# A change to a kernel

A Trainium2 kernel in Tile for eight cores. Each change is traced through the code before it is run; then its result is given, and at the end why.

## The inputs

From the reference program:

~~~python
D_MODEL = 1024
BATCH = 1
SEQ = 1024
DEPTH = 1
D_RNN = D_MODEL
RG_HEADS = 4
RG_BLOCK = D_RNN // RG_HEADS
RG_C = 8.0
CONV4_WIDTH = 4
D_CONV = D_MODEL
CONV3_WIDTH = 3
D_FF = ((8 * D_MODEL + 3 * 256 - 1) // (3 * 256)) * 256
PLE_DIM = 256
EPS = 1e-6
IN_SPLITS = (D_RNN, D_RNN, D_CONV, D_CONV, D_CONV, D_MODEL, D_MODEL)
W_IN = sum(IN_SPLITS)
IN_OFFSETS = tuple(int(v) for v in np.cumsum(IN_SPLITS)[:-1])
kernel_name = "hybrid_rglru_shortconv_block"
_drawn_inputs = setup_float32
def setup_float32(seed: int = 0) -> dict:
    key = jax.random.key(0)
    ks = jax.random.split(key, 20)
    def nrm(k, shape, fan_in):
        return jax.random.normal(k, shape, jnp.float32) * (fan_in ** -0.5)
    def gain(k, shape):
        return 1.0 + 0.05 * jax.random.normal(k, shape, jnp.float32)
    def bias(k, shape):
        return 0.02 * jax.random.normal(k, shape, jnp.float32)
    x = jax.random.normal(ks[0], (BATCH, SEQ, D_MODEL), jnp.float32)
    p = jax.random.normal(ks[1], (DEPTH, BATCH, SEQ, PLE_DIM), jnp.float32)
    g_mix = gain(ks[2], (DEPTH, D_MODEL))
    w_in = nrm(ks[3], (DEPTH, D_MODEL, W_IN), D_MODEL)
    conv4_w = nrm(ks[4], (DEPTH, CONV4_WIDTH, D_RNN), CONV4_WIDTH)
    conv4_b = bias(ks[5], (DEPTH, D_RNN))
    w_rg_r = nrm(ks[6], (DEPTH, RG_HEADS, RG_BLOCK, RG_BLOCK), RG_BLOCK)
    b_rg_r = bias(ks[7], (DEPTH, RG_HEADS, RG_BLOCK))
    w_rg_i = nrm(ks[8], (DEPTH, RG_HEADS, RG_BLOCK, RG_BLOCK), RG_BLOCK)
    b_rg_i = bias(ks[9], (DEPTH, RG_HEADS, RG_BLOCK))
    a_c = jax.random.uniform(ks[10], (DEPTH, D_RNN), jnp.float32, minval=0.9, maxval=0.999)
    a0 = a_c ** (1.0 / RG_C)
    lru_lambda = jnp.log(a0) - jnp.log1p(-a0)
    conv3_w = nrm(ks[11], (DEPTH, CONV3_WIDTH, D_CONV), CONV3_WIDTH)
    w_out = nrm(ks[12], (DEPTH, D_MODEL, D_MODEL), D_MODEL)
    g_ffn = gain(ks[13], (DEPTH, D_MODEL))
    w_gate_up = nrm(ks[14], (DEPTH, D_MODEL, 2 * D_FF), D_MODEL)
    w_down = nrm(ks[15], (DEPTH, D_FF, D_MODEL), D_FF)
    g_ple = gain(ks[16], (DEPTH, D_MODEL))
    w_ple_gate = nrm(ks[17], (DEPTH, D_MODEL, D_MODEL), D_MODEL)
    w_ple = nrm(ks[18], (DEPTH, PLE_DIM, D_MODEL), PLE_DIM)
    g_final = gain(ks[19], (D_MODEL,))
    return {"x": x, "p": p, "g_mix": g_mix, "w_in": w_in, "conv4_w": conv4_w,
            "conv4_b": conv4_b, "w_rg_r": w_rg_r, "b_rg_r": b_rg_r, "w_rg_i": w_rg_i,
            "b_rg_i": b_rg_i, "lru_lambda": lru_lambda, "conv3_w": conv3_w, "w_out": w_out,
            "g_ffn": g_ffn, "w_gate_up": w_gate_up, "w_down": w_down, "g_ple": g_ple,
            "w_ple_gate": w_ple_gate, "w_ple": w_ple, "g_final": g_final}
def setup_float32(seed=0):
    import zlib
    import numpy as np
    out = dict(_drawn_inputs(seed))
    spreads = {}
    factors = {'b_rg_r': 62.554, 'b_rg_i': 38.711, 'g_ple': 7.587}
    for name, (base, spread) in spreads.items():
        noise = np.random.default_rng([zlib.crc32(name.encode()), seed]).standard_normal(out[name].shape)
        drawn = base * np.exp(spread * noise) if base else spread * noise
        out[name] = __import__('jax').numpy.asarray(drawn.astype(out[name].dtype))
    for name, factor in factors.items():
        out[name] = (out[name] * factor).astype(out[name].dtype)
    return out
def setup_inputs():
    return {k: jnp.asarray(v).astype(jnp.bfloat16) for k, v in setup_float32(0).items()}
~~~

## The kernel

This version passes the check below. Lines that stand in the diff are not repeated here, as marked.

~~~python
from contextlib import ExitStack
from concourse import mybir, bass
from concourse.masks import make_identity
from concourse.libnrt import PhysicalAddress, get_dma_mask_from_physical, logical_to_physical_core_id
from concourse.replica_groups import get_hbm_peer
BF = mybir.dt.bfloat16
F32 = mybir.dt.float32
ALU = mybir.AluOpType
ACT = mybir.ActivationFunctionType
ET = mybir.EngineType
EPS = 1e-6
GROUPS = [list(range(8))]
HALF = 512
TOK = 64
FFH = 1408
CHUNKS = ((0, 512), (512, 512), (1024, 384))
def input_shard_spec():
    own = ("core_a", "core_b", "hbm")
    return {
        "w_rg_r": (None, None, None, "hbm"),
        "w_rg_i": (None, None, None, "hbm"),
        "b_rg_r": (None, ("core_a", "core_b"), "hbm"),
        "b_rg_i": (None, ("core_a", "core_b"), "hbm"),
        "lru_lambda": (None, own),
        "conv3_w": (None, None, own),
        "conv4_w": (None, None, own),
        "conv4_b": (None, own),
    }
def kernel(tc, ins, outs):
    nc = tc.nc
    pe, act, dve, pool, sp = nc.tensor, nc.scalar, nc.vector, nc.gpsimd, nc.sync
    pid = sp.partition_id()
    oth = (pid // 2) * 2 + (pid + 1) % 2
    with ExitStack() as es:
        cpool = es.enter_context(tc.sbuf_pool(name="const", bufs=1))
        wpool = es.enter_context(tc.sbuf_pool(name="wts", bufs=1))
        spool = es.enter_context(tc.sbuf_pool(name="stream", bufs=2))
        psum = es.enter_context(tc.psum_pool(name="psum", bufs=1))
        es.enter_context(tc.manual_schedule(engines={ET.PE, ET.Activation, ET.SP, ET.DVE, ET.Pool}))
        def mm_tile(name):
# ... lines 41 to 46 stand in the diff
        dve.memset(rowsA[:], 0.0)
        rowsC = cpool.tile([16, 128], BF, name="rowsC")
        dve.memset(rowsC[:], 0.0)
        expo = cpool.tile([128, 2], F32, name="expo")
        dve.memset(expo[:], -0.5)
        mone = cpool.tile([128, 1], F32, name="mone")
# ... lines 53 to 60 stand in the diff
        p1 = ppool.enter_context(tc.sbuf_pool(name="p1", bufs=1))
        queue = []
        def ld(out, in_, limit=896 * 1024):
            q = sp.dma_start(out=out, in_=in_)
            ahead = 0
            for other, size in reversed(queue):
                if ahead + size > limit:
                    tc.add_manual_dep(
                        q.ins, other.ins.name,
                        mybir.DependencyInfo(mybir.DependencyClass.Sync, mybir.DependencyReason.DATA),
                        reason="bound the loads in flight")
                    break
                ahead += size
            size = 2
            for n in out.shape:
                size *= n
            queue.append((q, size))
        x_ap = ins["x"][0]
        xraw = {}
        def load_x(tt):
            xraw[tt] = p1.tile([128, 1024], BF, name=f"xraw{tt}", tag="xraw", bufs=4)
            ld(xraw[tt][:], x_ap[tt * 128:(tt + 1) * 128, :])
        load_x(0)
        act.dma_start(out=rowsA[0:8, :], in_=ins["g_mix"][0].rearrange("(k p) -> k p", p=128))
        act.dma_start(out=rowsA[8:9, :], in_=ins["lru_lambda"][:, :])
        for tt in range(1, 4):
            load_x(tt)
        pool.dma_start(out=rowsA[9:13, :], in_=ins["conv4_w"][0])
        pool.dma_start(out=rowsA[13:14, :], in_=ins["conv4_b"][:, :])
        pool.dma_start(out=rowsA[14:17, :], in_=ins["conv3_w"][0])
        pool.dma_start(out=rowsA[17:18, :], in_=ins["b_rg_r"][0])
        pool.dma_start(out=rowsA[18:19, :], in_=ins["b_rg_i"][0])
        win = {}
        w_in = ins["w_in"][0].rearrange("(k p) c -> p k c", p=128)
# ... lines 95 to 107 stand in the diff
        for gi, nm in enumerate(("w_rg_r", "w_rg_i")):
            flat = ins[nm][0].rearrange("h i j -> (h i) j")
            ld(wrg[:, gi, 0, :], flat[bass.ds(pid * 128, 128), :])
# ... lines 111 to 123 stand in the diff
        pr = cpool.tile([128, 256], BF, name="pr")
        for s in range(2):
            ld(pr[s * 64:(s + 1) * 64, :], ins["p"][0, 0][bass.ds(pid * TOK + s * HALF, TOK), :])
        wgu_v = ins["w_gate_up"][0].rearrange("(k p) c -> p k c", p=128)
        for off, ln in CHUNKS:
            for base in (0, FFH, 2 * FFH, 3 * FFH):
                for kh in range(4):
                    sl = slice(kh * 2, kh * 2 + 2)
                    ld(wgu[:, sl, base + off:base + off + ln], wgu_v[:, sl, base + off:base + off + ln])
        gfin = cpool.tile([128, 512], BF, name="gfin")
        for c in range(2):
            ld(gfin[c * 64:(c + 1) * 64, :], ins["g_final"][c * 512:(c + 1) * 512].partition_broadcast(64))
        xbuf = p1.tile([128, 3 + 1024], BF, name="xbuf")
        vbuf = p1.tile([128, 2 + 1024], BF, name="vbuf")
        for t, n in ((xbuf, 3), (vbuf, 2)):
            dve.memset(t[:, 0:n], 0.0)
        hzero = cpool.tile([128, 1], F32, name="hzero")
        dve.memset(hzero[:], 0.0)
        hprev = [hzero[:]]
        def ft(name):
            return p1.tile([128, 512], F32, name=name, tag="f", bufs=5)
        def bt(name):
            return p1.tile([128, 512], BF, name=name, tag="b", bufs=7)
        colsA = cpool.tile([128, 32], F32, name="colsA")
        colsC = cpool.tile([128, 16], F32, name="colsC")
        def columns(rows, cols, n):
            t = tp_tile("tpr", [128, n])
            pe.transpose(t[:], rows[:], ident[0:n, 0:n])
            dve.tensor_copy(cols[:], t[:])
        gmix = lambda k: colsA[:, k:k + 1]
        lam = colsA[:, 8:9]
        w4 = [colsA[:, 9 + i:10 + i] for i in range(4)]
# ... lines 156 to 161 stand in the diff
        l2 = cpool.tile([128, 4], F32, name="l2")
        cc = cpool.tile([128, 2], F32, name="cc")
        def decay():
            act.activation(lt[:, 1:2], lam, ACT.Abs)
            act.activation(lt[:, 2:3], lt[:, 1:2], ACT.Exp, scale=-1.0)
            pool.tensor_scalar(lt[:, 3:4], lt[:, 2:3], 1.0, None, op0=ALU.add)
            act.activation(lt[:, 4:5], lt[:, 3:4], ACT.Ln)
            pool.tensor_scalar(lt[:, 5:6], lt[:, 3:4], -1.0, 1e-30, op0=ALU.add, op1=ALU.max)
            pool.tensor_tensor(lt[:, 6:7], lt[:, 5:6], mone[:], op=ALU.pow)
            pool.tensor_tensor(l2[:, 0:1], lt[:, 4:5], lt[:, 6:7], op=ALU.mult)
            pool.tensor_scalar(l2[:, 1:2], lt[:, 3:4], 1.0, None, op0=ALU.is_equal)
            pool.tensor_tensor(l2[:, 0:1], l2[:, 0:1], l2[:, 1:2], op=ALU.add)
            pool.tensor_tensor(l2[:, 2:3], l2[:, 0:1], lt[:, 2:3], op=ALU.mult)
            pool.tensor_scalar(l2[:, 3:4], lam, -1.0, 0.0, op0=ALU.mult, op1=ALU.max)
# ... lines 176 to 227 stand in the diff
            b = xbuf
            a0 = ft("cva")
            dve.tensor_scalar(a0[:], b[:, lo:lo + 512], w4[0], b4, op0=ALU.mult, op1=ALU.add)
            for j in range(1, 4):
                a1 = ft("cvb") if j < 3 else p1.tile([128, 512], BF, name="xc", tag="xc", bufs=2)
                dve.scalar_tensor_tensor(a1[:], b[:, lo + j:lo + j + 512], w4[j], a0[:], op0=ALU.mult, op1=ALU.add)
                a0 = a1
            return a0
        def entered(buffers, stream, sems=1):
            c = tc.collective(replica_groups=GROUPS, shared_outs=buffers, sems=sems, stream=stream)
            co = c.__enter__()
            return c, co, co.sems
        mTs = {}
        scrap = cpool.tile([128, 1], F32, name="scrap")
        def preload(func):
# ... lines 243 to 251 stand in the diff
            for arm in tc.SwitchCoreId([ET.Pool], n=128):
                peer = get_hbm_peer(arm.pa)
# ... lines 254 to 264 stand in the diff
            s0 = p1.tile([128, 512], F32, name="s0", tag="s0", bufs=1)
            pool.tensor_scalar(s0[:], vbuf[:, lo:lo + 512], w3[0], None, op0=ALU.mult)
            s1 = p1.tile([128, 512], F32, name="s1", tag="s1", bufs=1)
            pool.tensor_scalar(s1[:], vbuf[:, lo + 1:lo + 513], w3[1], None, op0=ALU.mult)
            s2 = p1.tile([128, 512], F32, name="s2", tag="s2", bufs=1)
            pool.tensor_scalar(s2[:], vbuf[:, lo + 2:lo + 514], w3[2], None, op0=ALU.mult)
            pool.tensor_tensor(s2[:], s2[:], s1[:], op=ALU.add)
            pool.tensor_tensor(s2[:], s2[:], s0[:], op=ALU.add)
            hook("X3")
            mT = spool.tile([128, 8, TOK], BF, name="mT")
            cx, co, (rem,) = entered([mT[:]], f"a{h}")
            psY = block(h, "Y")
            G = bt("G")
# ... lines 278 to 285 stand in the diff
                pe.matmul(pr_[:], wrg[:, gi, 0, :], xcw[:], start=True, stop=False)
# ... lines 287 to 292 stand in the diff
            act.activation(a[:], tr[:], ACT.Exp, bias=cc[:, 0:1], scale=cc[:, 0:1])
            th = ft("th")
            act.activation(th[:], tr[:], ACT.Tanh, bias=cc[:, 1:2], scale=cc[:, 1:2])
            ti = bt("ti")
            act.activation(ti[:], pg[1][:], ACT.Tanh, bias=hb[:, 1:2], scale=0.5)
            hook("rg")
            a2 = ft("a2")
            dve.tensor_tensor(a2[:], a[:], a[:], op=ALU.mult)
            m2 = ft("m2")
            dve.scalar_tensor_tensor(m2[:], a2[:], 1.0, th[:], op0=ALU.add, op1=ALU.mult)
            mu = ft("mu")
            act.activation(mu[:], m2[:], ACT.Sqrt, scale=0.25)
            preload(ACT.Gelu_apprx_tanh)
            wi = ft("wi")
            dve.scalar_tensor_tensor(wi[:], ti[:], 1.0, xcw[:], op0=ALU.add, op1=ALU.mult)
            yc = bt("yc")
            dve.tensor_tensor(yc[:], s2[:], psB[:], op=ALU.mult)
            u = ft("u")
            dve.tensor_tensor(u[:], wi[:], mu[:], op=ALU.mult)
            hs = p1.tile([128, 512], F32, name="hs", tag="hs", bufs=1)
            dve.tensor_tensor_scan(hs[:], a[:], u[:], hprev[0], op0=ALU.mult, op1=ALU.add)
            if h == 0:
                hprev[0] = cpool.tile([128, 1], F32, name="hlast")[:]
                dve.tensor_copy(hprev[0], hs[:, 511:512])
            psR = block(h, "GR")
            tR = bt("tR")
            act.activation(tR[:], psR[:], ACT.Tanh, scale=0.5)
            hook("GR")
            psG = block(h, "GC")
            tG = bt("tG")
            act.activation(tG[:], psG[:], ACT.Tanh, scale=0.5)
            if h == 1:
                preload(ACT.Silu)
            gh = bt("gh")
            dve.tensor_tensor(gh[:], G[:], hs[:], op=ALU.mult)
            e1 = bt("e1")
            dve.scalar_tensor_tensor(e1[:], tR[:], 1.0, gh[:], op0=ALU.add, op1=ALU.mult)
            e2 = bt("e2")
            dve.scalar_tensor_tensor(e2[:], tG[:], 1.0, yc[:], op0=ALU.add, op1=ALU.mult)
            m = p1.tile([128, 512], BF, name="m", tag="m", bufs=2)
            dve.tensor_tensor(m[:], e1[:], e2[:], op=ALU.add)
            n = co.remote_dma_broadcast_einops(mT[:], m[:], remote_sem=rem,
                                               rearrange="R p (S t) -> S p R t", sizes=dict(S=8))
            co.wait_inc(rem, n, acquire=[mT[:]])
            cx.__exit__(None, None, None)
            mTs[h] = mT
        x1 = [spool.tile([128, 512], F32, name=f"x1_{s}", bufs=1) for s in range(2)]
# ... lines 340 to 371 stand in the diff
                pe.matmul(ps[0:64, :ln], lhsT, ra, start=(i == 0), stop=(i == n - 1))
                pe.matmul(ps[64:128, :ln], lhsT, rb, start=(i == 0), stop=(i == n - 1))
        sums = {}
        def w_out_stage(s):
            ps = mm_tile("pso")
# ... lines 377 to 383 stand in the diff
            hT = hTs[s]
            base = 2 * FFH * up + off
            ps = mm_tile("gu")
            colmm(ps, [(hT[:, k % 4, k // 4, :], wgu[:, k, base:base + ln],
                        wgu[:, k, base + FFH:base + FFH + ln]) for k in range(8)], ln)
            pss[s, ci, up] = ps
        def gu_act(s, ci):
            ln = CHUNKS[ci][1]
            sl = sls[ci % 2]
            act.activation(sl[:, :ln], pss[s, ci, 0][:, :ln], ACT.Silu, scale=r_[s])
            dve.scalar_tensor_tensor(avs[s, ci][:, :ln], pss[s, ci, 1][:, :ln], r_[s], sl[:, :ln],
                                     op0=ALU.mult, op1=ALU.mult)
        def gu_chunk(s, ci):
            gu_mm(s, ci, 0)
            gu_mm(s, ci, 1)
            gu_act(s, ci)
        def act_T(s, ci):
            av = avs[s, ci]
            off, ln = CHUNKS[ci]
            nb = ln // 128
            tp = tp_tile("tpa", [128, 4, 2, TOK])
            for j in range(nb):
                pe.transpose(tp[:, j, :, :], av[:, j * 128:(j + 1) * 128], ident[:])
            j0 = off // 128
            dve.tensor_copy(aTs[s][:, j0:j0 + nb, :, :], tp[:, 0:nb, :, :])
        psd = {}
        def down(s, lo, hi, f0=0, fn=512):
            if lo == 0:
                psd[s] = aux_tile("psd")
            for kk in range(lo, hi):
                for c in range(2):
                    pe.matmul(psd[s][c * 64:(c + 1) * 64, 0:fn], aTs[s][:, kk % 11, kk // 11, :],
                              wd[:, kk, c * 512 + f0:c * 512 + f0 + fn], start=(kk == 0), stop=(kk == 21))
            if hi == 22:
                sl = slice(f0, f0 + fn)
                dve.tensor_tensor(xb[s][:, sl], psd[s][:, 0:fn], x1[s][:, sl], op=ALU.add)
                dve.tensor_tensor(x1[s][:, sl], psd[s][:, 0:fn], x1[s][:, sl], op=ALU.add)
                sq = spool.tile([128, 512], BF, name="sqs", tag="sqs", bufs=1)
                st = late.tile([128, 1], F32, name=f"sd{s}{f0}")
                act.activation(sq[:, 0:fn], x1[s][:, sl], ACT.Square, accum_out=st[:])
                sums.setdefault((s, "d"), []).append(st[:])
        def ple_p(s):
            ps = mm_tile("psp")
            colmm(ps, [(pT[:, k, s, :], wpl[:, k, 0:512], wpl[:, k, 512:1024]) for k in range(2)])
            act.activation(pps[s][:], ps[:], ACT.Copy, scale=0.5)
        def ple_q(s, sl):
            pool.tensor_tensor(x1[s][:, sl], x1[s][:, sl], pps[s][:, sl], op=ALU.add)
        psz = {}
        PIECES = (slice(0, 256), slice(256, 512))
        def ple_mm(s, f, ks=(0, 1, 2, 3, 4, 5, 6, 7), first=True, last=True):
            if first:
                psz[s, f] = mm_tile("psz")
            ps = psz[s, f]
            for k in ks:
                for c in range(2):
                    lo = c * 512 + f * 256
                    pe.matmul(ps[c * 64:(c + 1) * 64, 0:256], hTs[s][:, k % 4, k // 4, :], wpg[:, k, lo:lo + 256],
                              start=(first and k == ks[0]), stop=(last and k == ks[-1]))
        fin = {0: [], 1: []}
        def ple_act(s, f):
            sl = PIECES[f]
            act.activation(tgs[s][:, sl], psz[s, f][:, 0:256], ACT.Tanh, scale=r_[s])
        def ple_dve(s, f):
            sl = PIECES[f]
            tg = tgs[s][:, sl]
            dve.tensor_tensor(tg, tg, pps[s][:, sl], op=ALU.mult)
            dve.tensor_tensor(x1[s][:, sl], tg, x1[s][:, sl], op=ALU.add)
            sq = spool.tile([128, 512], BF, name="sqs", tag="sqs", bufs=1)
            st = late.tile([128, 1], F32, name=f"st{s}{f}")
            act.activation(sq[:, 0:256], x1[s][:, sl], ACT.Square, accum_out=st[:])
            fin[s].append(st[:])
        def out_send(s, co, sems):
            ev = wout[:, :, s * 512:(s + 1) * 512]
            for arm in tc.SwitchCoreId([ET.Pool], n=512):
                node, rank = arm.node_id_4, arm.logical % 8
                root = PhysicalAddress.from_phys(
                    logical_to_physical_core_id(arm.logical - rank, node), node_id=node)
                co.remote_dma(ev[:, rank, :], obs[s][:], remote_sem=sems[rank // 4], pid=root.pnc,
                              routing_id=root.rid,
                              dma_engine_mask=get_dma_mask_from_physical(arm.pa.phys, root.phys))
                if rank:
                    for sem, n in ((sems[0], 4), (sems[1], 2)):
                        for i in range(n):
                            co.remote_sem_update(sem, pid=arm.pa.pnc, routing_id=arm.pa.rid, dma_engine_mask=0xFFFF)
            for g, n in ((0, 64), (1, 32)):
                co.wait_inc(sems[g], n, acquire=[ev[:, g * 4:(g + 1) * 4, :]])
        def out_store(s):
            ev = wout[:, :, s * 512:(s + 1) * 512]
            o_v = outs[0][0].rearrange("(s r t) (c f) -> s c t r f", s=2, r=8, c=2)
            for arm in tc.SwitchCoreId([ET.SP], n=512):
                if arm.logical % 8 == 0:
                    for g in range(2):
                        for c in range(2):
# ... lines 477 to 530 stand in the diff
        late = es.enter_context(tc.sbuf_pool(name="late", bufs=1, reuse_waits="tile"))
        sls = [late.tile([128, 512], BF, name=f"sl{i}") for i in range(2)]
        avs = {}
        for s in range(2):
            for ci in range(3 - s):
                avs[s, ci] = late.tile([128, CHUNKS[ci][1]], BF, name=f"av{s}{ci}")
            aTs[s] = late.tile([128, 11, 2, TOK], BF, name=f"aT{s}")
        avs[1, 2] = avs[0, 2]
        wd = late.tile([128, 22, 1024], BF, name="wd")
        wpg = late.tile([128, 8, 1024], BF, name="wpg")
        wpl = late.tile([128, 2, 1024], BF, name="wpl")
        pT = late.tile([128, 2, 2, TOK], BF, name="pT")
        tgs = [late.tile([128, 512], F32, name=f"tg{s}") for s in range(2)]
        pps = [late.tile([128, 512], F32, name=f"pp{s}") for s in range(2)]
        obs = [late.tile([128, 512], BF, name=f"ob{s}") for s in range(2)]
        wd_v = ins["w_down"][0].rearrange("(k p) c -> p k c", p=128)
        for q in range(22):
# ... lines 548 to 572 stand in the diff
        for k in range(2):
            pe.transpose(tpp[:, k, :, :], pr[:, k * 128:(k + 1) * 128], ident[:])
        dve.tensor_copy(pT[:], tpp[:])
        ALL = slice(0, 512)
# ... lines 577 to 583 stand in the diff
        down(1, 8, 22, 0, 384)
        ple_q(1, A)
        ple_mm(0, 0)
        ple_act(0, 0)
        hidden_T(1, "g_ple", (0, 1, 2))
        ple_dve(0, 0)
        ple_mm(0, 1)
        ple_act(0, 1)
        ple_dve(0, 1)
        down(1, 0, 22, 384, 128)
# ... lines 594 to 600 stand in the diff
        ple_mm(1, 1, (3, 7), False, True)
        ple_act(1, 1)
# ... lines 603 to 611 stand in the diff
        out_store(0)
        out_store(1)
~~~

## The check

Each version is built for the chip and then run in the instruction-level simulator with its race detector on. The run must end, and the outputs must be finite and agree with the reference within bounds. A version can fail by a data race, a semaphore race, a deadlock, NaN or inf, wrong values, a read of memory that it has not written, or a refusal by the build. The simulator fills memory that was never written with NaN and refuses most reads of bytes that still belong to an earlier tile. Tile gives a tile its slot at its first write; tiles of one tag take their slots in the order in which the code first writes them, while other ready work may be reordered; a deadlock over slots is found when the kernel is built.

## Change 1, to the kernel above

~~~diff
--- before.py
+++ after.py
@@ -41,6 +41,8 @@
             return psum.tile([128, 512], F32, name=name, tag="mm", bufs=4)
         def aux_tile(name):
             return psum.tile([128, 512], F32, name=name, tag="aux", bufs=2)
+        def tp_f32(name):
+            return psum.tile([128, 512], F32, name=name, tag="tp", bufs=2)
         def tp_tile(name, shape):
             return psum.tile(shape, BF, name=name, tag="tp", bufs=2)
         rowsA = cpool.tile([32, 128], BF, name="rowsA")
@@ -53,8 +55,14 @@
         dve.memset(mone[:], -1.0)
         ident = cpool.tile([128, 128], BF, name="ident")
         make_identity(nc, ident[:])
-        pair = cpool.tile([128, 128], F32, name="pair")
-        dve.memset(pair[:], 0.0)
+        pairs = {}
+        for kf in (1, 4):
+            pairs[kf] = cpool.tile([128, 128], F32, name=f"pair{kf}")
+            dve.memset(pairs[kf][:], 0.0)
+            for a in range(2):
+                for b in range(2):
+                    dve.tensor_scalar(pairs[kf][a * 64:(a + 1) * 64, b * 64:(b + 1) * 64],
+                                      ident[a * 64:(a + 1) * 64, a * 64:(a + 1) * 64], kf / 1024, None, op0=ALU.mult)
         wout = wpool.tile([128, 8, 1024], BF, name="wout")
         wgu = wpool.tile([128, 8, 5632], BF, name="wgu")
         ppool = es.enter_context(ExitStack())
@@ -95,13 +103,18 @@
         def load_win(name, blk, idx):
             win[name] = p1.tile([128, 8, 128], BF, name="win_" + name)
             ld(win[name][:], w_in[:, :, bass.ds(idx * 128 + blk * 1024, 128)])
+        xs = []
+        def load_xs(s):
+            t = cpool.tile([128, 512], BF, name=f"xs{s}")
+            for c in range(2):
+                ld(t[c * 64:(c + 1) * 64, :],
+                   x_ap[bass.ds(pid * TOK + s * HALF, TOK), c * 512:(c + 1) * 512])
+            xs.append(t)
         load_win("Xw", 0, pid)
         load_win("C", 3, pid)
-        load_x(4)
-        load_x(5)
+        load_xs(0)
+        load_xs(1)
         load_win("X3", 4, pid)
-        load_x(6)
-        load_x(7)
         load_win("Y", 1, pid)
         load_win("B", 2, pid)
         wrg = p1.tile([128, 2, 2, 128], BF, name="wrg")
@@ -111,13 +124,6 @@
             ld(wrg[:, gi, 1, :], flat[bass.ds(oth * 128, 128), :])
         load_win("GR", 5, pid)
         load_win("GC", 6, pid)
-        xs = []
-        for s in range(2):
-            t = cpool.tile([128, 512], BF, name=f"xs{s}")
-            for c in range(2):
-                ld(t[c * 64:(c + 1) * 64, :],
-                   x_ap[bass.ds(pid * TOK + s * HALF, TOK), c * 512:(c + 1) * 512])
-            xs.append(t)
         w_out_v = ins["w_out"][0].rearrange("(k p) c -> p k c", p=128)
         for q in range(8):
             ld(wout[:, q, :], w_out_v[:, q, :])
@@ -156,6 +162,7 @@
         b4 = colsA[:, 13:14]
         w3 = [colsA[:, 14 + i:15 + i] for i in range(3)]
         hb = cpool.tile([128, 2], F32, name="hb")
+        gcol_mix = colsA[:, 0:8].rearrange("p (c j) -> p j c", c=2)
         gcol = {"g_ffn": colsC[:, 0:8].rearrange("p (c j) -> p j c", c=2),
                 "g_ple": colsC[:, 8:16].rearrange("p (c j) -> p j c", c=2)}
         lt = cpool.tile([128, 8], F32, name="lt")
@@ -176,52 +183,49 @@
             pool.tensor_tensor(lt[:, 7:8], l2[:, 2:3], l2[:, 3:4], op=ALU.add)
             pool.tensor_scalar(cc[:, 0:1], lt[:, 7:8], -4.0, None, op0=ALU.mult)
             pool.tensor_scalar(cc[:, 1:2], lt[:, 7:8], 4.0, None, op0=ALU.mult)
-        xT, xns, rss = {}, {}, {}
-        def front_sq(h, g, all_act):
-            if g == 0:
-                xT[h] = p1.tile([128, 8, 512], BF, name=f"xT{h}")
-                xns[h] = []
-            ms = p1.tile([128, 2], F32, name="ms", tag="ms", bufs=4)
-            me = p1.tile([128, 2], F32, name="me", tag="me", bufs=4)
-            rss[h, g] = p1.tile([128, 2], F32, name="rs", tag="rs", bufs=4)
+        xT = [p1.tile([128, 8, 512], BF, name="xT0"), p1.tile([128, 8, 8, TOK], BF, name="xT1")]
+        xns, rss = [], {}
+        def front_sq(g, all_act):
+            ms = p1.tile([128, 2], F32, name="ms", tag="ms", bufs=2)
+            me = p1.tile([128, 2], F32, name="me", tag="me", bufs=2)
+            rss[g] = p1.tile([128, 2], F32, name="rs", tag="rs", bufs=2)
             for i in range(2):
-                xr = xraw[h * 4 + g * 2 + i]
+                xr = xraw[g * 2 + i]
                 sq = p1.tile([128, 1024], BF, name="xn", tag="xn", bufs=4)
-                xns[h].append(sq)
+                xns.append(sq)
                 if i == 0 or all_act:
                     act.activation(sq[:], xr[:], ACT.Square, scale=1.0 / 32, accum_out=ms[:, i:i + 1])
                 else:
                     dve.scalar_tensor_tensor(sq[:], xr[:], 1.0 / 1024, xr[:], op0=ALU.mult, op1=ALU.mult,
                                              accum_out=ms[:, i:i + 1])
             pool.tensor_scalar(me[:], ms[:], EPS, None, op0=ALU.add)
-            pool.tensor_tensor(rss[h, g][:], me[:], expo[:, 0:2], op=ALU.pow)
-        def front_scale(h, g):
+            pool.tensor_tensor(rss[g][:], me[:], expo[:, 0:2], op=ALU.pow)
+        def front_scale(g):
             for i in range(2):
-                dve.tensor_scalar(xns[h][g * 2 + i][:], xraw[h * 4 + g * 2 + i][:], rss[h, g][:, i:i + 1], None,
-                                  op0=ALU.mult)
+                dve.tensor_scalar(xns[g * 2 + i][:], xraw[g * 2 + i][:], rss[g][:, i:i + 1], None, op0=ALU.mult)
         tps = {}
-        def front_Tmm(h, kp, toks, tag="tp"):
-            if toks[0] == 0:
-                tps[h, kp] = psum.tile([128, 2, 512], BF, name="tp", tag=tag, bufs=2 if tag == "tp" else 4)
-            tp = tps[h, kp]
+        def front_T(g, kp, tag):
+            tps[g, kp] = psum.tile([128, 2, 256], BF, name="tp", tag=tag, bufs=2 if tag == "tp" else 4)
             for kk in range(2):
                 k = kp * 2 + kk
-                for i in toks:
-                    pe.transpose(tp[:, kk, i * 128:(i + 1) * 128], xns[h][i][:, k * 128:(k + 1) * 128], ident[:])
-        def front_ev(h, kp, on_act):
+                for i in range(2):
+                    pe.transpose(tps[g, kp][:, kk, i * 128:(i + 1) * 128],
+                                 xns[g * 2 + i][:, k * 128:(k + 1) * 128], ident[:])
+        def front_ev(g, kp, on_act):
             for kk in range(2):
                 k = kp * 2 + kk
+                out = xT[0][:, k, g * 256:(g + 1) * 256]
                 if kk in on_act:
-                    act.activation(xT[h][:, k, :], tps[h, kp][:, kk, :], ACT.Copy, scale=gmix(k))
+                    act.activation(out, tps[g, kp][:, kk, :], ACT.Copy, scale=gmix(k))
                 else:
-                    dve.tensor_scalar(xT[h][:, k, :], tps[h, kp][:, kk, :], gmix(k), None, op0=ALU.mult)
-        def front_T(h, kp):
-            front_Tmm(h, kp, (0, 1, 2, 3))
-            front_ev(h, kp, (0,))
+                    dve.tensor_scalar(out, tps[g, kp][:, kk, :], gmix(k), None, op0=ALU.mult)
+        def block_mm(ps, h, name, lo=0, n=512):
+            for k in range(8):
+                rhs = xT[0][:, k, lo:lo + n] if h == 0 else xT[1][:, :, k, :]
+                pe.matmul(ps[:, lo:lo + n], win[name][:, k, :], rhs, start=(k == 0), stop=(k == 7))
         def block(h, name):
             ps = mm_tile("ps" + name)
-            for k in range(8):
-                pe.matmul(ps[:], win[name][:, k, :], xT[h][:, k, :], start=(k == 0), stop=(k == 7))
+            block_mm(ps, h, name)
             return ps
         def conv4(h):
             lo = h * 512
@@ -243,9 +247,12 @@
             act.activation(scrap[:], hzero[:], func)
         def half(h, hook):
             lo = h * 512
-            xco = p1.tile([128, 512], BF, name="xco", tag="xco", bufs=2)
-            cx, co, (rem,) = entered([xco[:]], f"x{h}")
-            ps = block(h, "Xw")
+            if h == 0:
+                cx, co, rem, xco, ps = first
+            else:
+                xco = p1.tile([128, 512], BF, name="xco", tag="xco", bufs=2)
+                cx, co, (rem,) = entered([xco[:]], f"x{h}")
+                ps = block(h, "Xw")
             act.copy(xbuf[:, 3 + lo:3 + lo + 512], ps[:])
             xcw = conv4(h)
             hook("Xw0")
@@ -254,11 +261,15 @@
                 co.remote_dma(xco[:], xcw[:], remote_sem=rem, pid=peer.peer_pid, routing_id=peer.peer_routing_id,
                               dma_engine_mask=peer.peer_dma_mask)
             co.wait_inc(rem, 16, acquire=[xco[:]])
-            cx.__exit__(None, None, None)
+            if h == 1:
+                cx.__exit__(None, None, None)
             hook("Xw")
             psC = block(h, "C")
             cC = bt("cC")
             act.copy(cC[:], psC[:])
+            if h == 0:
+                share_send(first_xn[0])
+                cx.__exit__(None, None, None)
             hook("C")
             psX = block(h, "X3")
             dve.tensor_tensor(vbuf[:, 2 + lo:2 + lo + 512], cC[:], psX[:], op=ALU.mult)
@@ -278,8 +289,8 @@
             act.activation(G[:], psY[:], ACT.Gelu_apprx_tanh)
             hook("Y")
             preload(ACT.Exp)
-            psB = block(h, "B")
-            hook("B")
+            if h == 0:
+                psB = block(h, "B")
             pg = []
             for gi in range(2):
                 pr_ = aux_tile("rg")
@@ -287,6 +298,8 @@
                 pg.append(pr_)
             for gi in range(2):
                 pe.matmul(pg[gi][:], wrg[:, gi, 1, :], xco[:], start=False, stop=True)
+            if h == 1:
+                psB = block(h, "B")
             tr = ft("tr")
             act.activation(tr[:], pg[0][:], ACT.Tanh, bias=hb[:, 0:1], scale=0.5)
             a = p1.tile([128, 512], F32, name="a", tag="a", bufs=1)
@@ -340,32 +353,34 @@
         xb = [spool.tile([128, 512], BF, name=f"xb_{s}", bufs=1) for s in range(2)]
         r_ = {}
         hTs, aTs = {}, {}
-        def stats_a(s):
+        def stats_a(src, name):
             sq = spool.tile([128, 512], BF, name="sqs", tag="sqs", bufs=1)
-            ss = spool.tile([128, 1], F32, name="ss", tag="ss", bufs=2)
-            act.activation(sq[:], x1[s][:], ACT.Square, accum_out=ss[:])
+            ss = cpool.tile([128, 1], F32, name=name)
+            act.activation(sq[:], src[:], ACT.Square, accum_out=ss[:])
             return ss
-        def stats_b(parts, name):
+        def stats_b(parts, name, psum_tile=None):
             n = len(parts)
             me = cpool.tile([128, n], F32, name=name + "m")
             r = cpool.tile([128, n], F32, name=name)
             for i, (ss, k) in enumerate(parts):
-                pm = aux_tile("pm")
+                pm = (psum_tile or aux_tile)("pm")
                 for j, t in enumerate(ss):
-                    pe.matmul(pm[:, 0:1], pair[:], t, start=(j == 0), stop=(j == len(ss) - 1))
-                dve.tensor_scalar(me[:, i:i + 1], pm[:, 0:1], k / 1024, k * EPS, op0=ALU.mult, op1=ALU.add)
+                    pe.matmul(pm[:, 0:1], pairs[k][:], t, start=(j == 0), stop=(j == len(ss) - 1))
+                dve.tensor_scalar(me[:, i:i + 1], pm[:, 0:1], k * EPS, None, op0=ALU.add)
             pool.tensor_tensor(r[:], me[:], expo[:, 0:n], op=ALU.pow)
             return [r[:, i:i + 1] for i in range(n)]
-        def hidden_T(s, g, js=(0, 1, 2, 3)):
+        def transposed(out, src, gains, js):
             n = len(js)
             tp = tp_tile("tph", [128, n, 2, TOK])
             for i, j in enumerate(js):
-                pe.transpose(tp[:, i, :, :], xb[s][:, j * 128:(j + 1) * 128], ident[:])
+                pe.transpose(tp[:, i, :, :], src[:, j * 128:(j + 1) * 128], ident[:])
+            sl = slice(js[0], js[0] + n)
+            dve.tensor_tensor(out[:, sl, :, :], tp[:],
+                              gains[:, sl, :].unsqueeze(3).to_broadcast([128, n, 2, TOK]), op=ALU.mult)
+        def hidden_T(s, g, js=(0, 1, 2, 3)):
             if js[0] == 0:
                 hTs[s] = spool.tile([128, 4, 2, TOK], BF, name="hT", tag="hT", bufs=2)
-            sl = slice(js[0], js[0] + n)
-            dve.tensor_tensor(hTs[s][:, sl, :, :], tp[:],
-                              gcol[g][:, sl, :].unsqueeze(3).to_broadcast([128, n, 2, TOK]), op=ALU.mult)
+            transposed(hTs[s][:], xb[s], gcol[g], js)
         def colmm(ps, k_pairs, ln=512):
             n = len(k_pairs)
             for i, (lhsT, ra, rb) in enumerate(k_pairs):
@@ -377,7 +392,7 @@
             colmm(ps, [(mTs[s][:, k, :], wout[:, k, 0:512], wout[:, k, 512:1024]) for k in range(8)])
             dve.scalar_tensor_tensor(xb[s][:], ps[:], 0.5, xs[s][:], op0=ALU.mult, op1=ALU.add)
             dve.scalar_tensor_tensor(x1[s][:], ps[:], 0.5, xs[s][:], op0=ALU.mult, op1=ALU.add)
-            sums[s] = stats_a(s)
+            sums[s] = stats_a(x1[s], f"ss{s}")
         pss = {}
         def gu_mm(s, ci, up):
             off, ln = CHUNKS[ci]
@@ -477,54 +492,59 @@
                             sp.dma_start(out=o_v[s, c][:, g * 4:(g + 1) * 4, :],
                                          in_=ev[c * 64:(c + 1) * 64, g * 4:(g + 1) * 4, :])
         warm = tp_tile("warm", [128, 128])
-        for i in range(56):
+        for i in range(50):
             pe.transpose(warm[:], ident[:], ident[:])
-        front_sq(0, 0, False)
-        front_sq(0, 1, True)
-        front_scale(0, 0)
-        front_scale(0, 1)
+        xco0 = p1.tile([128, 512], BF, name="xco", tag="xco", bufs=2)
+        cx0, co0, sems0 = entered([xco0[:], xT[1][:]], "x0", sems=2)
+        front_sq(0, False)
+        front_sq(1, True)
+        front_scale(0)
+        front_scale(1)
         for kp in range(4):
-            front_Tmm(0, kp, (0, 1), "tp" if kp < 2 else "mm")
-        colt = aux_tile("colt")[:].bitcast(BF)[:, 0:32]
-        pe.transpose(colt, rowsA[:], ident[0:32, 0:32])
-        dve.tensor_copy(colsA[:], colt)
+            front_T(0, kp, "tp" if kp < 2 else "mm")
+            if kp == 1:
+                colt = aux_tile("colt")[:].bitcast(BF)[:, 0:32]
+                pe.transpose(colt, rowsA[:], ident[0:32, 0:32])
+                dve.tensor_copy(colsA[:], colt)
+                front_ev(0, 0, (0,))
+        for kp in range(1, 4):
+            front_ev(0, kp, (0,))
+        psXw = mm_tile("psXw")
+        block_mm(psXw, 0, "Xw", 0, 256)
         for kp in range(4):
-            front_Tmm(0, kp, (2, 3))
-            front_ev(0, kp, (0,) if kp < 3 else ())
+            front_T(1, kp, "tp" if kp < 2 else "mm")
+            front_ev(1, kp, (0,) if kp < 3 else ())
+        block_mm(psXw, 0, "Xw", 256, 256)
         decay()
         pool.dma_start(out=rowsC[0:8, :], in_=ins["g_ffn"][0].rearrange("(k p) -> k p", p=128))
         pool.dma_start(out=rowsC[8:16, :], in_=ins["g_ple"][0].rearrange("(k p) -> k p", p=128))
+        first = (cx0, co0, sems0[0], xco0, psXw)
+        xh = p1.tile([128, 8, TOK], BF, name="xh")
+        def share_norm():
+            ss = stats_a(xs[1], "ssx")
+            (r,) = stats_b([([ss[:]], 1)], "rx", tp_f32)
+            xn1 = p1.tile([128, 512], BF, name="xn1")
+            dve.tensor_scalar(xn1[:], xs[1][:], r, None, op0=ALU.mult)
+            return xn1
+        def share_send(xn1):
+            transposed(xh[:].rearrange("p (c j) t -> p j c t", c=2), xn1, gcol_mix, (0, 1, 2, 3))
+            n = co0.remote_dma_broadcast_einops(
+                xT[1][:].rearrange("p r k t -> p r (k t)"), xh[:].rearrange("p k t -> p (k t)"),
+                remote_sem=sems0[1], repeat="R p f -> S p R f")
+            co0.wait_inc(sems0[1], n, acquire=[xT[1][:]])
         def hook0(at):
             if at == "Xw0":
-                front_sq(1, 0, True)
-            elif at == "Xw":
+                first_xn.append(share_norm())
                 dve.tensor_scalar(hb[:], colsA[:, 17:19], 0.5, None, op0=ALU.mult)
-                for a in range(2):
-                    for b in range(2):
-                        dve.tensor_copy(pair[a * 64:(a + 1) * 64, b * 64:(b + 1) * 64],
-                                        ident[a * 64:(a + 1) * 64, a * 64:(a + 1) * 64])
-            elif at == "C":
-                front_sq(1, 1, True)
-                front_scale(1, 0)
-            elif at == "X3":
-                front_scale(1, 1)
-            elif at == "B":
-                for kp in (0, 1):
-                    front_Tmm(1, kp, (0, 1, 2, 3))
-                    front_ev(1, kp, ())
-            elif at == "rg":
-                for kp in (2, 3):
-                    front_Tmm(1, kp, (0, 1, 2, 3))
-                    front_ev(1, kp, ())
+        first_xn = []
         def hook1(at):
             if at == "C":
                 columns(rowsC, colsC, 16)
             elif at == "Y":
                 w_out_stage(0)
-            elif at == "B":
+            elif at == "rg":
                 hidden_T(0, "g_ffn")
-            elif at == "rg":
-                (r_[0],) = stats_b([([sums[0][:]], 1.0)], "r0")
+                (r_[0],) = stats_b([([sums[0][:]], 1)], "r0", tp_f32)
         half(0, hook0)
         half(1, hook1)
         ppool.close()
@@ -548,25 +568,25 @@
             ld(wd[:, q, :], wd_v[:, q, :])
         ld(wpl[:], ins["w_ple"][0].rearrange("(k p) c -> p k c", p=128))
         wpg_v = ins["w_ple_gate"][0].rearrange("(k p) c -> p k c", p=128)
-        for q in range(8):
+        for q in (0, 1, 2, 4, 5, 6, 3, 7):
             ld(wpg[:, q, :], wpg_v[:, q, :])
         gu_chunk(0, 0)
-        gu_chunk(0, 1)
+        gu_mm(0, 1, 0)
         w_out_stage(1)
+        gu_mm(0, 1, 1)
+        gu_act(0, 1)
+        hidden_T(1, "g_ffn")
         act_T(0, 0)
-        gu_mm(0, 2, 0)
-        hidden_T(1, "g_ffn")
-        gu_mm(0, 2, 1)
-        gu_act(0, 2)
-        (r_[1],) = stats_b([([sums[1][:]], 1.0)], "r1")
+        (r_[1],) = stats_b([([sums[1][:]], 1)], "r1")
         cx, co, sems = entered([wout[:]], "o", sems=4)
+        gu_chunk(1, 0)
         act_T(0, 1)
-        gu_chunk(1, 0)
-        act_T(0, 2)
         gu_chunk(1, 1)
         act_T(1, 0)
+        gu_chunk(0, 2)
+        act_T(1, 1)
         gu_chunk(1, 2)
-        act_T(1, 1)
+        act_T(0, 2)
         down(0, 0, 22)
         act_T(1, 2)
         tpp = tp_tile("tpp", [128, 2, 2, TOK])
@@ -577,7 +597,7 @@
         A, B = slice(0, 384), slice(384, 512)
         down(1, 0, 8, 0, 384)
         hidden_T(0, "g_ple")
-        (r_[0],) = stats_b([(sums[0, "d"], 4.0)], "h0")
+        (r_[0],) = stats_b([(sums[0, "d"], 4)], "h0")
         ple_p(0)
         ple_p(1)
         ple_q(0, ALL)
@@ -594,7 +614,7 @@
         ple_mm(1, 0, (0, 1, 2, 4, 5, 6), True, False)
         ple_mm(1, 1, (0, 1, 2, 4, 5, 6), True, False)
         hidden_T(1, "g_ple", (3,))
-        rf0, r_[1] = stats_b([(fin[0], 1.0), (sums[1, "d"], 4.0)], "h1")
+        rf0, r_[1] = stats_b([(fin[0], 1), (sums[1, "d"], 4)], "h1")
         ple_q(1, B)
         ple_mm(1, 0, (3, 7), False, True)
         ple_act(1, 0)
@@ -603,9 +623,10 @@
         dve.scalar_tensor_tensor(obs[0][:], x1[0][:], rf0, gfin[:], op0=ALU.mult, op1=ALU.mult)
         out_send(0, co, sems[0:2])
         ple_dve(1, 0)
+        pool.tensor_tensor(x1[1][:, 0:256], x1[1][:, 0:256], gfin[:, 0:256], op=ALU.mult)
         ple_dve(1, 1)
-        dve.tensor_tensor(x1[1][:], x1[1][:], gfin[:], op=ALU.mult)
-        (rf1,) = stats_b([(fin[1], 1.0)], "rf1")
+        pool.tensor_tensor(x1[1][:, 256:512], x1[1][:, 256:512], gfin[:, 256:512], op=ALU.mult)
+        (rf1,) = stats_b([(fin[1], 1)], "rf1")
         dve.tensor_scalar(obs[1][:], x1[1][:], rf1, None, op0=ALU.mult)
         out_send(1, co, sems[2:4])
         cx.__exit__(None, None, None)
~~~

### Trace

1. The diff in order.
- `tp_f32`: [128,512] F32 under tag "tp".
- `pair` becomes `pairs[1]` and `pairs[4]`, scaled by kf/1024.
- `load_x(4..7)` goes; the `xs` loads come earlier.
- `gcol_mix` is a view of colsA[:, 0:8].
- The front handles only half 0, in two groups of 256 tokens; `xT[1]` becomes [128,8,8,64].
- `half` takes `first`; the "x0" collective has two semaphores and stays open through "C"; psB moves for h=1.
- `stats_a`, `stats_b`, `transposed` and `hidden_T` are refactored.
- `share_norm` and `share_send` broadcast the normalised second half.
- hook1 moves `hidden_T` and `stats_b` to "rg".
- The order of `w_out_stage(1)`, gu chunks and `act_T` changes; the `wpg` load order changes.
- The tail multiplies gfin on Pool in two pieces.

2. Pairs. `ident` is made first. Block (a,b) then reads ident[a,a] from the same partitions it writes, so pairs[1] sums partitions p and p+64 with weight 1/1024. `dve.tensor_scalar(me[...], pm[:, 0:1], k * EPS, None, op0=ALU.add)` completes mean plus EPS. For k=4 both terms are multiplied by 4, as before. Callers pass 1 or 4, and both keys exist. All of `pairs` is written, so no NaN arises.

3. PSUM slots. Tags are mm 4, aux 2, tp 2: eight banks, and `tp_f32` is exactly 2 KiB. Front: `warm` takes a tp slot, then front_T(0,0) and (0,1) take tp, the latter after warm. (0,2) and (0,3) take mm, psXw is mm number three, (1,2) number four, and (1,3) reuses the bank of (0,2). That bank was evacuated by `front_ev(0, 2)`, which stands earlier and does not depend on later PE work. No cycle.

4. Does the second `start=True` in psXw destroy columns 0:256? The first group ended with k=7. By the Trainium skill's PSUM page, the first matmul of a group clears bits over the bank, not data. The second group writes 256:512 only, and `act.copy(..., ps[:])` reads after both. Values stand.

5. The broadcast layout. xs[1] partition c*64+t holds token 512+pid*64+t, columns c*512 on. The transpose of block j gives [p, (c t)], feature c*512+j*128+p, so k=c*4+j. `xh[:].rearrange("p (c j) t -> p j c t", c=2)` puts it at k, and the gains use the same split. The output has three free dimensions with t innermost, and only tp comes from PSUM. Core R lands at xT[1][:, R, :, :]; `xT[1][:, :, k, :]` gives 8*64=512 tokens in r*64+t order. Correct.

6. Semaphores of "x0". `rem` is sems0[0], waited to 16; the broadcast uses sems0[1] and its own n. Each core sends xco before waiting for xco, and sends xh before waiting for xT[1]. Nothing sent depends on a peer's later step, so the Pool waits do not form a ring. `first` and `first_xn` are bound before `half(0, hook0)`. The exit comes before "a0" is entered, after both waits.

7. share_norm on the engines: ACT squares xs[1], PE sums, DVE adds EPS, Pool takes the power, DVE scales. `xn1` is written before `share_send` reads it, and `colsA` was written in the front. h=1 psB now follows the rg matmuls; psB is read only by `yc`, later. pso in "Y" precedes them and needs mTs[0], complete by then.

8. Space. Late stage: wout+wgu 106496; stream 11264; late 88832 plus seven small tiles; const about 5568 plus 24 small tiles. With small tiles at their own size the total is 212344 bytes, against 212992 (208 KiB). With 32 bytes for each small tile it is 213152, 160 over. The front stage, with p1 at 88320 including xn1 and xh, is smaller. The growth over the old kernel is about 600 bytes. Whether the builder's limit is crossed depends on its rounding and on the exact limit, which the Trainium skill gives only approximately; the doubt stays open but small.

9. The reordered FFN. Buffers: avs[0,0], avs[0,1], avs[0,2], avs[1,0], avs[1,1] are separate, then `avs[1, 2] = avs[0, 2]`. That alias is not in the diff. Does every reader of avs[0,2] still come before the writer for s=1? New order: gu_chunk(0,0); gu(0,1) around w_out_stage(1); act_T(0,0); gu_chunk(1,0); act_T(0,1); gu_chunk(1,1); act_T(1,0); gu_chunk(0,2); act_T(1,1); gu_chunk(1,2); act_T(0,2); down(0,0,22); act_T(1,2).

10. Run it. gu_chunk(0,2) writes avs[0,2] by `dve.scalar_tensor_tensor(avs[s, ci][:, :ln], ...)`, 384 columns. gu_chunk(1,2) then writes the same tile with s=1 values. Only then does act_T(0,2) run `pe.transpose(tp[:, j, :, :], av[:, j * 128:(j + 1) * 128], ident[:])` on it. In the old order act_T(0,2) stood ahead of gu_chunk(1,2). Tile orders accesses by the trace order, so the read follows the second write: no race is reported, and the data are the second half's.

11. Consequence. aTs[0][:, 8:11] holds a for s=1, both halves c. down(0,0,22) reads kk%11 = 8, 9, 10 from it, i.e. kk 8..10 and 19..21: 6 of 22 contraction blocks, multiplied by the right w_down rows but the wrong tokens' activations. Every token of output half 0 gets finite, wrong FFN sums on every core, with about a quarter of the FFN terms replaced by unrelated ones. act_T(1,2) rereads the tile and gets the correct s=1 data.

12. The rest. sls[ci%2] is rewritten only after its DVE reader. wpg rows are all loaded, only in another order. In the tail, Pool multiplies x1[1][:, 0:256] after `ple_dve(1, 0)` has written and squared that slice; its operands are SBUF. stats fin[1] uses the unmultiplied squares, in order. No fault there.

13. Weighing. The overwrite of avs[0,2] holds on every schedule and raises no detector message. The space total is a lesser chance of an earlier refusal. The forecast is a completed run whose first-half outputs disagree with the reference.

Verdict before the run: it gives wrong values (chance of passing: 4 in 100).

### Result

The version was refused by the build.

~~~text
ValueError: Not enough space for pool "late" with 86.96875 kb per partition, max_allocated=0 in MemoryType.SB. There was 86.65625 kb per partition left
Pool allocated at kernel.py:655
~~~

## Trying a fix

Pool "late" asks for 86.96875 kb, 89056 bytes: 88832 for its large tiles and 224 for seven one-column tiles at 32 bytes. Only 86.65625 kb, 88736 bytes, were left, so it is 320 short. The new const tiles, a second 512-byte pair matrix and the extra statistics, set this off; step 8 left it open. A repair must free 320 bytes and also cure the overwrite of steps 9 to 11. The third chunks can use `avs[0, 0]` and `avs[0, 1]`: in the new order `act_T(0, 0)` precedes `gu_chunk(0, 2)`, and `act_T(0, 1)` precedes `gu_chunk(1, 2)`. That drops a 768-byte tile, separates the two third chunks and keeps the change's order, where moving `act_T(0, 2)` would free nothing.

~~~diff
--- before.py
+++ after.py
@@ -553,8 +553,8 @@
         avs = {}
         for s in range(2):
-            for ci in range(3 - s):
+            for ci in range(2):
                 avs[s, ci] = late.tile([128, CHUNKS[ci][1]], BF, name=f"av{s}{ci}")
             aTs[s] = late.tile([128, 11, 2, TOK], BF, name=f"aT{s}")
-        avs[1, 2] = avs[0, 2]
+        avs[0, 2], avs[1, 2] = avs[0, 0], avs[0, 1]
         wd = late.tile([128, 22, 1024], BF, name="wd")
         wpg = late.tile([128, 8, 1024], BF, name="wpg")
~~~

Pool "late" falls to 88288 bytes, 448 below what was left. Both reused tiles have 512 columns and the third chunks touch only 384, so every transposed column is written first. Tile orders each rewrite after the earlier transposes. The new risk is one more write-after-read on two tiles, which the code order already satisfies. The build stopped before the new early broadcast was simulated, so a hidden race there is the larger doubt. Chance of passing: 84 in 100.

The patched version passed the check.

The run confirms that the build now finds room for "late" and that the outputs agree with the reference; it was not run on a chip. The patch cures the shortage and frees more than the missing bytes. It gives up the separate buffer for `avs[0, 2]`, so a third chunk's write waits for the transposes of an earlier chunk. No run tested the separation of the two third chunks alone, so the harm of the old alias is not shown.

## Why change 1 failed

The rule is Tile's padding: an SBUF tile takes a multiple of 32 bytes per partition, however narrow it is, and the pools open together have to fit.

The change leaves "late" as it was and spends room before it:
- Two `pairs` tiles of 512 bytes replace one `pair`: +512.
- `ss` gives up two 32-byte buffers in the stream pool for three const tiles ("ss0", "ss1", "ssx"): +32.
- `stats_b(..., "rx", tp_f32)` adds "rx" and "rxm": +64.

That is 608 bytes. Without them 89344 bytes would have been left, 288 more than "late" needs, which is why the same pool fitted before.

On a chip. The build refuses this version, so no program exists and nothing reaches a chip.

The trace in hindsight. Step 8 went wrong. It reached "With 32 bytes for each small tile it is 213152, 160 over" and then left "the doubt stays open but small". Tile pads to 32 bytes, so the unpadded total of 212344 should have been discarded and the overrun ranked ahead of any run-time fault. The limit of about 208 KiB was only approximate; the message shows 320 bytes missing, and the other 160 are not accounted for by the printed tiles. The growth of about 600 bytes was right.

Step 13 ranked wrong values above a refusal that comes before any run.

Two smaller slips did not bear on the result. Step 1 says that hook1 moves `stats_b` to "rg"; it already stood there, and only `hidden_T` moved. Step 6 speaks of "the Pool waits": `co.wait_inc` by default executes nothing and holds no engine; this core's later accesses of the buffers in `acquire=` wait for the count. Its conclusion that no ring forms stands.

The fault of steps 9 to 11 stands in the failing version's code, but the build stopped before its effect could be seen. The patched version does not have it, since the two third chunks no longer share a tile.

To carry over. When a change adds or widens tiles in a kernel whose SBUF is nearly full, sum every set of pools open together, each tag times its `bufs`, with each tile rounded up to 32 bytes per partition. Treat a padded total over the limit as a build refusal that precedes any fault in values.
